# A change to a kernel

A Trainium2 kernel in Tile. Each change is traced through the code before it is run; then its result is given, and at the end why.

## The inputs

From the reference program:

~~~python
D_MODEL = 1024
BATCH = 1
SEQ = 1024
DEPTH = 1
GRID_W = 64
D_MIX = D_MODEL
D_CONV = D_MIX // 2
D_ATTN = D_MIX - D_CONV
HEAD_DIM = 64
N_HEADS = D_ATTN // HEAD_DIM
CONV_WIDTH = 31
NA_ROWS = 8
NA_COLS = 16
D_FF = -(-8 * D_MODEL // (3 * 256)) * 256
D_IN = 2 * D_CONV + 3 * D_ATTN
EPS = 1e-6
kernel_name = "hybrid_conformer_conv_neighbourhood_attn_block"
_drawn_inputs = setup_inputs
def setup_inputs(seed: int = 0) -> dict:
    key = jax.random.key(seed)
    ks = jax.random.split(key, 16)
    f32 = jnp.float32
    n = lambda k, shape, s: (jax.random.normal(k, shape, f32) * s).astype(f32)
    return {
        "x": n(ks[0], (BATCH, SEQ, D_MODEL), 1.0),
        "norm1_g": 1.0 + n(ks[1], (DEPTH, D_MODEL), 0.02),
        "w_in": n(ks[2], (DEPTH, D_MODEL, D_IN), D_MODEL ** -0.5),
        "q_norm_g": 1.0 + n(ks[3], (DEPTH, HEAD_DIM), 0.02),
        "k_norm_g": 1.0 + n(ks[4], (DEPTH, HEAD_DIM), 0.02),
        "rpb": n(ks[5], (DEPTH, N_HEADS, 2 * NA_ROWS - 1, 2 * NA_COLS - 1), 0.1),
        "dw_kernel": n(ks[6], (DEPTH, CONV_WIDTH, D_CONV), CONV_WIDTH ** -0.5),
        "dw_bias": n(ks[7], (DEPTH, D_CONV), 0.02),
        "conv_ln_g": 1.0 + n(ks[8], (DEPTH, D_CONV), 0.02),
        "conv_ln_b": n(ks[9], (DEPTH, D_CONV), 0.02),
        "w_out": n(ks[10], (DEPTH, D_MIX, D_MODEL), D_MIX ** -0.5),
        "norm2_g": 1.0 + n(ks[11], (DEPTH, D_MODEL), 0.02),
        "w_gate": n(ks[12], (DEPTH, D_MODEL, D_FF), D_MODEL ** -0.5),
        "w_up": n(ks[13], (DEPTH, D_MODEL, D_FF), D_MODEL ** -0.5),
        "w_down": n(ks[14], (DEPTH, D_FF, D_MODEL), D_FF ** -0.5),
    }
def setup_inputs(seed=0):
    import zlib
    import numpy as np
    out = dict(_drawn_inputs(seed))
    spreads = {}
    factors = {'norm1_g': 5.151,
     'q_norm_g': 8.0,
     'k_norm_g': 8.0,
     'rpb': 5.783,
     'dw_bias': 11.391,
     'conv_ln_g': 19.796,
     'conv_ln_b': 19.197,
     'norm2_g': 4.093}
    for name, (base, spread) in spreads.items():
        noise = np.random.default_rng([zlib.crc32(name.encode()), seed]).standard_normal(out[name].shape)
        drawn = base * np.exp(spread * noise) if base else spread * noise
        out[name] = __import__('jax').numpy.asarray(drawn.astype(out[name].dtype))
    for name, factor in factors.items():
        out[name] = (out[name] * factor).astype(out[name].dtype)
    return out
~~~

## The kernel

This version passes the check below. Parts that the changes do not touch are left out, as marked.

~~~python
import numpy as np
import concourse.bass as bass
import concourse.tile as tile
from concourse import bacc, bass_utils, mybir
F32 = mybir.dt.float32
F32R = mybir.dt.float32r
AF = mybir.ActivationFunctionType
OP = mybir.AluOpType
PSUM = bass.MemoryType.PSUM
P = 128
D = 1024
S = 1024
KB = D // P
DC = 512
NH = 8
HD = 64
CW = 31
FF = 2816
FB = FF // P
EPS = 1e-6
NEG = -1e30
GW = 64
AR = 12
SIDE = (16, 17, 18, 19, 20, 21, 22)
WIN = ((0, 24, 8), (8, 32, 0), (24, 32, 0), (40, 24, 0))
# ... lines 26 to 56 left out
def body(tc, a):
    from contextlib import ExitStack
    with ExitStack() as ctx:
        build(ctx, tc, a)
def build(ctx, tc, a):
    nc = tc.nc
    pe, act, dve, pool = nc.tensor, nc.scalar, nc.vector, nc.gpsimd
    sb = ctx.enter_context(tc.tile_pool(name="sb", bufs=1))
    ps = ctx.enter_context(tc.tile_pool(name="ps", bufs=1, space=PSUM))
    ctx.enter_context(tc.manual_schedule())
    dr = ctx.enter_context(tc.tile_pool(name="dr", bufs=1, space=bass.MemoryType.DRAM))
    def T(tag, shape, bufs, name, dt=F32):
        return sb.tile(shape, dt, tag=tag, bufs=bufs, name=name)
    def G(name, dt=F32):
        return T("G", [P, 1024], 25, name, dt)
    def R(name):
        return T("R", [P, 1024], 3, name)
    def H(name, dt=F32):
        return T("H", [P, 4096], 6, name, dt)
    def ST(name, dt=F32):
        return T("st", [P, 512], 5, name, dt)
    def SM(name, n=8):
        return T("sm", [P, 8], 16, name)[:, :n]
    def mm(name):
        return ps.tile([P, 512], F32, tag="mm", bufs=4, name=name)
    def tp(name):
        return ps.tile([P, 512], F32, tag="tp", bufs=2, name=name)
    def cv(name):
        return ps.tile([P, 1024], F32, tag="cv", bufs=1, name=name)
    def split(hi, lo, src, sub=(pool,)):
        act.copy(hi, src)
        n = src.shape[-1] // len(sub)
        for i, eng in enumerate(sub):
            sl = slice(i * n, (i + 1) * n)
            eng.tensor_tensor(*[w[..., sl] for w in (lo, src, hi.bitcast(F32))], OP.subtract)
    def mac(acc, l, r, start, stop):
        (lh, ll), (rh, rl) = l, r
        pe.matmul(acc, lh, rh, start=start, stop=False, skip_group_check=True)
        pe.matmul(acc, lh, rl, start=False, stop=False, skip_group_check=True)
        pe.matmul(acc, ll, rh, start=False, stop=stop, skip_group_check=True)
    def lr(w):
        return w[:, :512], w[:, 512:]
    woven = []
    def weave():
        if woven:
            woven.pop(0)()
    def unravel():
        while woven:
            weave()
    chunks, raws = [], {}
    pos = [0, 0]
    def want(src, name, dst, sub=(pool,)):
        chunks.append((src, name, dst, sub))
    def issue():
        if pos[0] < len(chunks):
            src, name, _, _ = chunks[pos[0]]
            if pos[0] not in raws:
                raws[pos[0]] = R(name + "r")
            d = raws[pos[0]]
            if len(src.shape) == 3:
                d = d.rearrange("p (k m) -> p k m", k=src.shape[1])
            sl = slice(512 if name == "wk0" else 0, None)
            nc.sync.dma_start(d[:, sl], src[:, sl])
            pos[0] += 1
    def take(n=1, ahead=True):
        for _ in range(n):
            i = pos[1]
            while pos[0] <= i:
                issue()
            _, _, dst, sub = chunks[i]
            hi, lo = dst()
            split(hi, lo, raws.pop(i), sub)
            pos[1] += 1
            if ahead and pos[0] < i + 4:
                issue()
    def take_parts(jobs, n=4, sub=pool):
        i = pos[1]
        hi, lo = chunks[i][2]()
        w = 1024 // n
        def part(o):
            sl = slice(o, o + w)
            split(hi[:, sl], lo[:, sl], raws[i][:, sl], (sub,))
            if o + w == 1024:
                raws.pop(i)
                issue()
        pos[1] += 1
        jobs.extend(lambda o=o: part(o) for o in range(0, 1024, w))
    def g_pair(name, into):
        def dst():
            hl = (G(name + "h", F32R), G(name + "l", F32R))
            into.append(hl)
            return hl
        return dst
# ... lines 150 to 160 left out
    def wo_dst(d, k0):
        def dst():
            if (d, k0 // 4) not in woq:
                woq[d, k0 // 4] = H(f"wo{d}{k0}", F32R)
            q = woq[d, k0 // 4]
            o = k0 % 4 * 1024
            hl = (q[:, o:o + 1024], q[:, o + 1024:o + 2048])
            for j in range(2):
                wo[d, k0 + j] = [w[:, j * 512:(j + 1) * 512] for w in hl]
            return hl
        return dst
# ... lines 172 to 177 left out
    FIRST, SECOND, ALL = slice(0, 256), slice(256, 512), slice(0, 512)
    def load_x(t):
        x_t[t] = G(f"x{t}")
        nc.sync.dma_start(x_t[t], a["x"][t * P:(t + 1) * P, :])
    def load_xt(h, kp, sl):
        if (h, kp) not in xr:
            xr[h, kp] = G(f"xt{h}{kp}").rearrange("p (k s) -> p k s", s=512)
        ks = slice(1, 2) if (h, kp, sl) == (0, 0, FIRST) else slice(0, 2)
        nc.sync.dma_start(xr[h, kp][:, ks, sl], a["xt"][h, kp][:, ks, sl])
# ... lines 187 to 215 left out
    t1 = [dr.tile([NH, 16, 15, ncol], F32, name=f"t1{ty}") for ty, ncol in enumerate((24, 32, 24))]
    tf = {(rh, ty): dr.tile([16, 8, NH, AR * t1[ty].shape[-1]], F32, name=f"tf{rh}{ty}")
          for rh in range(2) for ty in range(3)}
    def rstd_of(ss, scale, name):
        n = ss.shape[-1]
        sd = SM(name + "d", n)
        act.activation(sd, ss, AF.Sqrt, bias=eps, scale=scale)
        r = SM(name + "r", n)
        dve.reciprocal(r, sd)
        return r
    r1 = T("r1", [P, 8], 1, "r1")
    def h_split(h, k, sl):
        src, g = xr[h, k // 2][:, k % 2, sl], g1[:, k:k + 1]
        if (h, sl) == (0, FIRST) and k < 2:
            g = xa[:, 256 + k:257 + k]
            if k == 0:
                src = xa[:, :256]
        hi, lo = [w[:, k, sl] for w in hT[h]]
        act.activation(hi, src, AF.Copy, scale=g)
        dve.scalar_tensor_tensor(lo, src, g, hi.bitcast(F32), OP.mult, OP.subtract)
    def bn_sum(t, ss=None):
        st, mv = T("bn", [P, 2, 6], 2, f"sb{t}"), SM(f"sv{t}", 2)
        ss = SM(f"s1{t}", 1) if ss is None else ss
        for i in range(2):
            dve.bn_stats(st[:, i], x_t[t][:, i * 512:(i + 1) * 512])
        dve.bn_aggr(mv, st)
        dve.scalar_tensor_tensor(ss, mv[:, 0:1], mv[:, 0:1], mv[:, 1:2], OP.mult, OP.add)
        return ss, 1.0
    def sq_sum(t, ss=None):
        ss = SM(f"s1{t}", 1) if ss is None else ss
        act.activation(cv(f"j{t}"), x_t[t], AF.Square, accum_out=ss)
        return ss, 1.0 / D
    def stats1(t):
        root1(t, *(bn_sum if t % 2 else sq_sum)(t))
    def root1(t, ss, scale):
        n = ss.shape[-1]
        sd = SM(f"sd1{t}", n)
        act.activation(sd, ss, AF.Sqrt, bias=eps, scale=scale)
        dve.reciprocal(r1[:, t:t + n], sd)
    rb = []
    def r_rows(h):
        if not rb:
            rb.append(G("rb"))
        pt = tp(f"rb{h}")
        for i in range(4):
            pe.transpose(pt[:, i * P:(i + 1) * P], r1[:, 4 * h + i:4 * h + i + 1].to_broadcast([P, P]), ident)
        dve.tensor_copy(rb[0][:, h * 512:(h + 1) * 512], pt)
    def nat(n, t, bank=mm):
        z = bank(f"z{n}{t}")
        h, o = divmod(t * P, 512)
        for k in range(KB):
            mac(z, [q[:, k, o:o + P] for q in hT[h]],
                [q[:, (k % 2) * 512:(k % 2) * 512 + 512] for q in wn[n][k // 2]], k == 0, k == KB - 1)
            weave()
        return z
    u = []
    def span(t):
        lo, hi = max(0, 15 - t), min(S, S + 15 - t)
        return slice(lo, hi), slice(lo + t - 15, hi + t - 15)
# ... lines 275 to 312 left out
    def side():
        next(sides, None)
    conv = conv_taps()
    def pump(n):
        for _ in range(n):
            if not next(conv, False):
                return
# ... lines 320 to 333 left out
    def head_scale(n, t, z, sd):
        r = SM(f"r{n}{t}")
        dve.reciprocal(r, sd)
        zn = ST(f"zn{n}{t}")
        dve.scalar_tensor_tensor(zn.rearrange("p (h d) -> p h d", d=HD), z.rearrange("p (h d) -> p h d", d=HD),
                                 r1[:, t:t + 1], r[:, :, None].to_broadcast([P, NH, HD]), OP.mult, OP.mult)
        return zn
    def head_T(n, t, zn):
        pt = tp(f"zt{n}{t}")
        for c in range(4):
            pe.transpose(pt[:, c * P:(c + 1) * P], zn[:, c * P:(c + 1) * P], ident)
        if n == 0:
            q5 = qT.rearrange("p c (h b j i) -> p c h b j i", h=2, b=4, j=16)
            p5 = pt.rearrange("p (c i b j) -> p c i b j", c=4, i=2, j=16)
            for i in range(2):
                act.activation(q5[:, :, t // 4, :, :, 2 * (t % 4) + i], p5[:, :, i], AF.Copy, scale=qgs)
        else:
            act.activation(kT[:, :, t * P:(t + 1) * P], pt.rearrange("p (c s) -> p c s", s=P), AF.Copy, scale=kg)
    vd = dr.tile([S, 512], F32, name="vd")
    def value_out(t, z):
        vs = ST(f"vs{t}")
        act.activation(vs, z, AF.Copy, scale=r1[:, t:t + 1])
        nc.scalar.dma_start(vd[t * P:(t + 1) * P, :], vs)
    pend = []
    def step(post=None, n_taps=4):
        todo = pend[:]
        pend.clear()
        if post is not None:
            pend.append(post)
        behind()
        for f in todo:
            f(n_taps)
        if not todo:
            pump(n_taps)
        side()
    def head_post(n, t, z, lag=7):
        def f(n_taps):
            sd = head_sq(n, t, z)
            pump(2 + {(1, 5): 3, (0, 1): 2}.get((n, t), 0))
            zn = head_scale(n, t, z, sd)
            pump(1)
            woven.extend([lambda: None] * lag)
            woven.append(lambda: head_T(n, t, zn))
        return f
    def glu_step(c, h, part, accs, extra=None):
        acc = accs[part] = mm(f"gl{c}{h}{part}")
        w = [q.rearrange("p (k m) -> p k m", m=P) for q in wag[1 - part, c][0]]
# ... lines 381 to 385 left out
        def gate(n_taps):
            sg = accs["sg"] = ST(f"sg{c}{h}")
            row = rb[0][:, h * 512:(h + 1) * 512]
            dve.tensor_tensor(sg, acc, row, OP.mult)
            act.activation(sg, sg, AF.Sigmoid)
            pump(2 if (c, h) == (1, 0) else 1)
            dve.tensor_tensor(sg, sg, row, OP.mult)
            pump(n_taps - 2)
        def val(n_taps):
            if h == 0:
                u.append([G(f"u{c}"), False])
            dve.tensor_tensor(u[c][0][:, h * 512:(h + 1) * 512], acc, accs["sg"], OP.mult)
            u[c][1] = h == 1
            pump(3)
# ... lines 400 to 404 left out
        def fill1(ty):
            n = 15 * t1[ty].shape[-1]
            nc.sync.dma_start(t1[ty].rearrange("h j u b -> (h j) (u b)"), neg[:, :n])
        def fill2(rh, ty):
            n = 3 * AR * t1[ty].shape[-1] if ty != 1 else 2 * AR * 32
            for o in range(0, NH * AR * t1[ty].shape[-1], n):
                w = min(n, NH * AR * t1[ty].shape[-1] - o)
                nc.sync.dma_start(tf[rh, ty].rearrange("j i h c -> (j i) (h c)")[:, o:o + w], neg[:, :w])
        def run(ty, j):
            b0, shift = ((max(j - 8, 0), 15), (j, 7), (min(j, 8), 7))[ty]
            o = b0 - j + shift
            nc.sync.dma_start(t1[ty][:, j, :, b0:b0 + 16], a["rpb"][:, :, o:o + 16])
        def rows_of(rh, ty, i):
            ncol = t1[ty].shape[-1]
            a0 = max(i - 4, 0) if rh == 0 else min(i, 4)
            u0 = a0 - i + (7 if rh == 0 else 3)
            nc.sync.dma_start(tf[rh, ty][:, i, :, a0 * ncol:(a0 + 8) * ncol],
                              t1[ty][:, :, u0:u0 + 8, :].rearrange("h j u b -> j h (u b)"))
# ... lines 423 to 431 left out
    def behind(n=6):
        for _ in range(n):
            if aside_dma:
                aside_dma.pop(0)()
    def project(n, t, post):
        z = nat(n, t)
        step(post(n, t, z))
    zs = [mm(f"z1{t}") for t in range(4)]
    def four(kp, js, ts):
        for j, t in ((j, t) for j in js for t in ts):
            k = 2 * kp + j
            mac(zs[t], [q[:, k, t * P:(t + 1) * P] for q in hT[0]],
                [q[:, j * 512:(j + 1) * 512] for q in wn[1][kp]], k == 0, k == KB - 1)
    def first_two(j):
        for part in range(2):
            for t in range(2):
                hi, lo = [q[:, j, t * P:(t + 1) * P] for q in hT[0]]
                wh, wl = [q[:, j * 512:(j + 1) * 512] for q in wn[1][0]]
                if part == 0:
                    pe.matmul(zs[t], hi, wh, start=j == 0, stop=False, skip_group_check=True)
                    pe.matmul(zs[t], lo, wh, start=False, stop=False, skip_group_check=True)
                else:
                    pe.matmul(zs[t], hi, wl, start=False, stop=False, skip_group_check=True)
# ... lines 455 to 490 left out
    for at_, k in zip((3, 4, 6, 7), range(4)):
# ... lines 492 to 522 left out
    def table(rh, ty):
        n = AR * t1[ty].shape[-1]
        src = tf[rh, ty].rearrange("j i h c -> (j i) (h c)")
        if rh == 0 and ty == 0:
            parts = [(G(f"tab{k}")[:, :n * min(3, NH - 3 * k)], 3 * k) for k in range(3)]
        else:
            parts = [(H(f"tab{rh}{ty}")[:, :NH * n], 0)]
        heads = []
        for w, h0 in parts:
            nc.sync.dma_start(w, src[:, h0 * n:h0 * n + w.shape[-1]])
            heads += [w[:, o:o + n] for o in range(0, w.shape[-1], n)]
        return heads
    vwt, vw = {}, {}
    def load_vw(cb, *gs):
        c0, ncol, _ = WIN[cb]
        if gs[0] % 2 == 0:
            vwt[cb, gs[0] // 2] = G(f"vw{cb}{gs[0]}").rearrange("p (g d) -> p g d", d=512)
        w = vwt[cb, gs[0] // 2]
        for r in range(4):
            nc.sync.dma_start(w[r * ncol:(r + 1) * ncol, gs[0] % 2:gs[-1] % 2 + 1, :],
                              vd.rearrange("(g r c) d -> r c g d", r=4, c=GW)[r, c0:c0 + ncol, gs[0]:gs[-1] + 1, :])
        for g in gs:
            vw[cb, g] = w[:4 * ncol, g % 2, :]
    k4 = kT.rearrange("p c (r w) -> p c r w", w=GW)
    order = [(rh, cb) for cb in (0, 3, 1, 2) for rh in range(2)]
    tab, et, es, pTs, os_, at, sums, pp, mx, cvs = {}, {}, {}, {}, {}, {}, {}, {}, {}, {}
    def score_mm(i):
# ... lines 550 to 555 left out
        for hh in range(2):
            s = (mm(f"s{i}{hh}") if s2 is None else lr(s2)[hh])[:, :AR * ncol]
            pe.matmul(s, qT[hh * HD:(hh + 1) * HD, hp, t * P:(t + 1) * P],
                      k4[hh * HD:(hh + 1) * HD, hp, rh * 4:rh * 4 + AR, c0:c0 + ncol], start=True, stop=True)
            out.append(s)
        return out
    def score_max(i, hh, s):
        s_, hp = divmod(i, 4)
        rh, cb = order[s_]
        if i not in es:
            et[i] = G(f"e{i}").rearrange("p (h n) -> p h n", h=2)
            es[i] = et[i][:, :, :AR * WIN[cb][1]]
            sums[i] = SM(f"rs{i}", 2)
        mx[i, hh] = SM(f"mx{i}{hh}", 1)
        dve.tensor_tensor_reduce(out=es[i][:, hh], in0=s[hh], in1=tab[rh, cb][2 * hp + hh], scale=-1.0,
                                 scalar=3.0e38, op0=OP.add, op1=OP.min, accum_out=mx[i, hh])
    def score_exp(i, hh):
        e = es[i][:, hh]
        act.activation(e, e, AF.Exp, bias=mx.pop((i, hh)), scale=-1.0, accum_out=sums[i][:, hh:hh + 1])
    def both(i, s):
        for hh in range(2):
            score_max(i, hh, s)
            score_exp(i, hh)
    def score_norm(i):
        rs = sums.pop(i)
        dve.reciprocal(rs, rs)
        for hh in range(2):
            pool.tensor_scalar(es[i][:, hh], es[i][:, hh], rs[:, hh:hh + 1], 1.0, op0=OP.mult, op1=OP.mult)
    def flip(i):
        s_, hp = divmod(i, 4)
        m = 4 * WIN[order[s_][1]][1]
        if i % 2 == 0:
            cvs[i] = cv(f"p{i}")
        pp[i] = lr(cvs[i]) if i % 2 == 0 else [mm(f"p{i}{hh}") for hh in range(2)]
        for hh, pt in enumerate(pp[i]):
            for g in range(3):
                pe.transpose(pt[:m, g * P:(g + 1) * P], es[i][:, hh, g * m:(g + 1) * m], ident)
    def flip_out(i, hh=None):
        m = 4 * WIN[order[i // 4][1]][1]
        w = et[i][:m, :, :384]
        pTs[i] = [w[:, h].rearrange("p (n q) -> p n q", q=P) for h in range(2)]
        if hh is None:
            dve.tensor_copy(w, cvs[i].rearrange("p (h n) -> p h n", h=2)[:m, :, :384])
        else:
            act.copy(w[:, hh], pp[i][hh][:m, :384])
    def weigh(i):
        s_, hp = divmod(i, 4)
        rh, cb = order[s_]
        if hp == 0:
            os_[s_] = tp(f"o{s_}").rearrange("p (c q) -> p c q", c=4)
        for g in range(3):
            for hh in range(2):
                c = (2 * hp + hh) * HD
                pe.matmul(os_[s_][hh * HD:(hh + 1) * HD, hp], vw[cb, rh + g][:, c:c + HD], pTs[i][hh][:, g],
                          start=g == 0, stop=g == 2)
    def evac_hi(s_):
        rh, cb = order[s_]
        if rh == 0:
            at[cb] = [G(f"at{cb}{w}", F32R).rearrange("p (c t q) -> p c t q", c=4, t=2) for w in range(2)]
        act.copy(at[cb][0][:, :, rh], os_[s_])
    def evac_lo(s_, cs=slice(0, 4)):
        rh, cb = order[s_]
        hi, lo = [w[:, cs, rh] for w in at[cb]]
        dve.tensor_tensor(lo, os_[s_][:, cs], hi.bitcast(F32), OP.subtract)
    def value(t):
        z = nat(2, t, mm if t < 6 else tp)
        step(lambda n_taps: (value_out(t, z), pump(n_taps)))
    jobs = []
    def load_window(cb):
        load_vw(cb, 0, 1)
        load_vw(cb, 2, 3)
# ... lines 627 to 648 left out
    def second():
        both(2, score_mm(2))
        score_norm(2)
# ... lines 652 to 658 left out
    xd = dr.tile([S, D], F32, name="xd")
    cm, x2, xn = [], {}, {}
    def lhs(k, t):
        if k < 4:
            return [w[:, k, t * P:(t + 1) * P] for w in cm]
        return [w[:, k - 4, t // 4, :] for w in at[t % 4]]
    def proj(t, d, acc, ks):
        for k in ks:
            mac(acc, lhs(k, t), wo[d, k], k == 4, k == 3)
            weave()
    def conv_T(t):
        y = cv(f"y{t}")[:, :512] if t in (0, 3) else tp(f"y{t}")
        for c in range(4):
            pe.transpose(y[:, c * P:(c + 1) * P], u[c][0][:, t * P:(t + 1) * P], ident)
        return y
    cs = {}
    def conv_stats(t, y):
        st6, mv, sd = SM(f"bs{t}", 6), SM(f"bm{t}", 2), SM(f"bd{t}", 1)
        dve.bn_stats(st6, y)
        dve.bn_aggr(mv, st6)
        act.activation(sd, mv[:, 1:2], AF.Sqrt, bias=eps)
        cs[t] = y, mv, sd
        if 1 <= t <= 4:
            conv_scale(t - 1)
        if t >= 4:
            conv_scale(t)
# ... lines 685 to 697 left out
    def conv_silu(h, c):
        y = tp(f"z{h}{c}")
        for i in range(4):
            pe.transpose(y[:, i * P:(i + 1) * P], xh[4 * h + i][:, c * P:(c + 1) * P], ident)
        act.activation(y, y, AF.Silu, bias=lnb[:, c:c + 1], scale=lng[:, c:c + 1])
        hi, lo = [w[:, c, h * 512:(h + 1) * 512].rearrange("p (b j i) -> p b j i", b=4, j=16) for w in cm]
        split(hi, lo, y.rearrange("p (i b j) -> p b j i", b=4, j=16), (dve,))
    def rows(ap, t):
        rh, cb = divmod(t, 4)
        return ap.rearrange("(h i w) d -> h w i d", h=2, w=GW)[rh, cb * 16:cb * 16 + 16, :, :]
    def load_x2(t):
        x2[t] = G(f"x2{t}")
        nc.sync.dma_start(x2[t], rows(a["x"], t))
    def resid(t, d, acc):
        dve.tensor_tensor(x2[t][:, d * 512:(d + 1) * 512], acc, x2[t][:, d * 512:(d + 1) * 512], OP.add)
    acc0, xh = [], []
    def attn_half(t):
        acc0.append(mm(f"pj{t}"))
        proj(t, 0, acc0[t], range(4, 8))
    def fill(*ks):
        if not acc0:
            act.activation(warm, eps, AF.Sqrt)
            acc0.append(mm("pj0"))
        proj(0, 0, acc0[0], ks)
# ... lines 722 to 782 left out
    attn_half(3)
    cc = cv("pj45")
    acc0 += [cc[:, :512], cc[:, 512:]]
    proj(4, 0, acc0[4], range(4, 8))
# ... lines 787 to 798 left out
                    weave()
        for t in ts:
            resid(t, 0, acc0[t])
    for t in range(6, 8):
        load_x2(t)
        acc0.append(mm(f"pj{t}"))
        proj(t, 0, acc0[t], (4, 5, 6, 7, 0, 1, 2, 3))
        take(2)
        resid(t, 0, acc0[t])
    sd2 = {}
    def norm2(t):
        nc.sync.dma_start(xd[t * P:(t + 1) * P, :], x2[t])
        ss = SM(f"s2{t}", 1)
        act.activation(cv(f"jk{t}"), x2[t], AF.Square, accum_out=ss)
        sd2[t] = SM(f"r2{t}d", 1)
        act.activation(sd2[t], ss, AF.Sqrt, bias=eps, scale=1.0 / D)
    def norm2_out(t):
        r = SM(f"r2{t}r", 1)
        dve.reciprocal(r, sd2[t])
        xn[t] = G(f"xn{t}")
        dve.scalar_tensor_tensor(xn[t], x2[t], r, g2b, OP.mult, OP.mult)
    HK, QF, I0 = KB // 2, FB // 2, 6
    raw_gu, top, tsum = {}, {}, {}
    def load_gu(i, j):
        if i < FB:
            raw_gu[i, j] = R(f"gu{i}{j}")
            nc.sync.dma_start(raw_gu[i, j], a["gu"][ms[i], j])
    def t_sums(i, ns):
        (b11, b21), (b12, b22) = lr(raw_gu[i, 0]), lr(raw_gu[i, 1])
        for n in ns:
            if n in (1, 3):
                tsum[i, n // 2] = G(f"ts{i}{n}")
            o = lr(tsum[i, (n - 1) // 2])[(n - 1) % 2]
            l, r = ((b12, b11), (b22, lr(tsum[i, 0])[0]), (b22, b12), (b21, lr(tsum[i, 0])[1]))[n - 1]
            dve.tensor_tensor(o, l, r, OP.subtract)
    ORDER = ("m1", "m6", "m2", "m5", "m7", "m3", "m4")
    ms = [m + h * QF for m in range(QF) for h in range(2)]
    products = [(i, p) for p in ("m1", "m2", "m6", "m5", "m7", "m4", "m3") for i in range(2)]
    PARTS = {"m1": {-7: ("P1", "P6"), -5: ("P2", "P5", "P7"), -3: ("P3", "P4")}, "m2": {-1: ("P1", "P6"), 0: ("P2", "P5", "P7"), 2: ("P3", "P4")}}
    products += [(i, p) for i in range(2, FB) for p in ORDER if i < I0 or p not in PARTS]
    starts = {i: products.index((i, "m6")) for i in range(I0, FB, 2)}
    parts_at = {n0 + o: (m, i, g) for i, n0 in starts.items() for m, at_ in PARTS.items() for o, g in at_.items()}
    LEAD = {"load": 3, "P1": 1, "P6": 1, "P7": 1, "P4": 1}
    tasks = [(n, ip) for n, ip in enumerate(products)]
    for n, (m, i, g) in parts_at.items():
        tasks += [(n - LEAD[q] - 0.5, (m, i, q)) for q in (("load",) if "P1" in g else ()) + g if q in LEAD]
    tasks.sort(key=lambda w: w[0])
    quad, raw4, sum4 = {}, {}, {}
    def prep_part(m, i, p):
        j, o = (m, i), 512 * (m == "m2")
        if p == "load":
            raw4[j] = G(f"qr{i}{m}")
            for b in range(2):
                nc.sync.dma_start(raw4[j][:, b * 512:(b + 1) * 512], a["gu"][ms[i + b], 0][:, o:o + 512])
            return
        w = raw4[j]
        w11, w12, w21, w22 = [w[:, o:o + 256] for o in range(0, 1024, 256)]
        if p == "P1":
            quad[j, 0] = lr(G(f"qa{i}{m}", F32R))
            split(*quad[j, 0], w[:, :512], (pool,))
        elif p == "P6":
            sum4[j] = G(f"qs{i}{m}")
            s1, s2, s3, s4 = [sum4[j][:, o:o + 256] for o in range(0, 1024, 256)]
            for o, l, r, op in ((s1, w21, w22, OP.add), (s2, s1, w11, OP.subtract),
                                (s3, w11, w21, OP.subtract), (s4, w12, s2, OP.subtract)):
                dve.tensor_tensor(o, l, r, op)
            quad[j, 1] = lr(G(f"qb{i}{m}", F32R))
            split(*quad[j, 1], sum4[j][:, :512], (pool,))
        elif p == "P7":
            quad[j, 2] = lr(G(f"qc{i}{m}", F32R))
            split(*quad[j, 2], sum4[j][:, 512:], (pool,))
        else:
# ... lines 871 to 873 left out
    tok_raw, tok4, tmp4, pair_sl = {}, {}, {}, [None]
    def quarter_of(m, q):
        k, c = divmod(q, 2)
        k = 2 * k + HK * (m == "m2")
        return [w[:, k:k + 2, c * 256:c * 256 + 256] for w in h2]
    def tok_full(m, q):
        if (m, q // 2) not in tok_raw:
            tok_raw[m, q // 2] = G(f"qt{m}{q // 2}").rearrange("p (c k s) -> p c k s", c=2, s=256)
        hi, lo = quarter_of(m, q)
        pool.tensor_tensor(tok_raw[m, q // 2][:, q % 2], hi.bitcast(F32), lo.bitcast(F32), OP.add)
    def tok_sum(m, n):
        x11, x12, x21, x22 = [tok_raw[m, g][:, c] for g in range(2) for c in range(2)]
        o, l, r = {1: (x11, x12, x11), 3: (x12, x22, x12), 2: (x22, x22, x11), 4: (x21, x21, x22)}[n]
        dve.tensor_tensor(o, l, r, OP.subtract)
    def tok_split(m, n):
        g, c = {1: (0, 0), 2: (1, 1), 3: (0, 1), 4: (1, 0)}[n]
        if n == 4:
            tok4[m, n] = quarter_of(m, 1)
        else:
            t = G(f"qT{n}{m}", F32R).rearrange("p (w k s) -> p w k s", w=2, s=256)
            tok4[m, n] = [t[:, 0], t[:, 1]]
        split(*tok4[m, n], tok_raw[m, g][:, c], (pool,))
    TOK = {12: (tok_full, "m1", 0), 13: (tok_full, "m1", 1), 15: (tok_full, "m1", 3), 17: (tok_full, "m1", 2),
           18: (tok_sum, "m1", 1), 19: (tok_sum, "m1", 3), 20: (tok_sum, "m1", 2), 21: (tok_sum, "m1", 4),
           22: (tok_split, "m1", 2), 24: (tok_split, "m1", 1), 25: (tok_split, "m1", 3), 36: (tok_split, "m1", 4),
           26: (tok_full, "m2", 0), 27: (tok_full, "m2", 1), 28: (tok_full, "m2", 3), 29: (tok_full, "m2", 2),
           30: (tok_sum, "m2", 1), 31: (tok_sum, "m2", 3), 32: (tok_sum, "m2", 2), 33: (tok_sum, "m2", 4),
           34: (tok_split, "m2", 2), 37: (tok_split, "m2", 1), 39: (tok_split, "m2", 3), 40: (tok_split, "m2", 4)}
    def part(m, i, p):
        j = (m, i)
        if p == "P1":
            tmp4[j] = ST(f"qu{i}{m}"), {}
        t, banks = tmp4[j]
        w = {"P1": 0, "P2": 0, "P6": 1, "P5": 1, "P3": 1}.get(p, 2)
        if p in ("P1", "P6", "P7"):
            banks[w] = (tp if w == 2 else mm)(f"q{i}{w}{m}")
        acc = banks[w][:, :256]
        q, h = {"P1": (0, 0), "P2": (0, 1), "P5": (1, 0), "P6": (1, 1), "P7": (2, 0), "P3": (2, 1), "P4": (3, 0)}[p]
        l = [w[:, h * 256:h * 256 + 256] for w in quad[j, q]]
        n = {"P5": 1, "P6": 2, "P7": 3, "P4": 4}.get(p)
        r = tok4[m, n] if n else quarter_of(m, {"P1": 0, "P2": 2, "P3": 3}[p])
        for k in range(2):
            mac(acc, [w[:, k * P:(k + 1) * P] for w in l], [w[:, k] for w in r],
                k == 0 and p in ("P1", "P6", "P7"), k == 1)
        c1, u = t[:, :256], t[:, 256:]
        if p == "P2":
            if m == "m1":
                gt[i], gt[i + 1] = G(f"g{i}"), G(f"g{i + 1}")
            else:
                sl[i], sl[i + 1] = lr(cv(f"sl{i}"))
        to = gt if m == "m1" else sl
        o = {"P2": lambda: to[i][:, :256], "P3": lambda: to[i][:, 256:512], "P4": lambda: to[i + 1][:, :256],
             "P5": lambda: to[i + 1][:, 256:512], "P7": lambda: to[i + 1][:, 256:512], "P1": lambda: c1,
             "P6": lambda: u}[p]()
        r = gt[i + 1][:, 768:] if m == "m2" else o
        if p in ("P1", "P2"):
            act.copy(o, acc)
        else:
            dve.tensor_tensor(r if p == "P5" else o, acc, {"P4": u, "P7": r}.get(p, c1), OP.add)
        if m == "m2" and p in ("P3", "P4"):
            b = i + (p == "P4")
            dve.tensor_tensor(sl[b], sl[b], gt[b][:, :512], OP.add)
            act.activation(sl[b], sl[b], AF.Silu)
    def prep(n=1, upto=None):
        while tasks and (n > 0 if upto is None else tasks[0][0] <= upto):
            n -= 1
            job = tasks.pop(0)[1]
            if len(job) == 3:
                prep_part(*job)
                continue
            i, p = job
            if i < 2:
                if i == 1 and p in ("m6", "m5"):
                    t_sums(i, (1, 2) if p == "m6" else (3, 4))
            elif p == ("m1" if i < I0 else "m6"):
                t_sums(i, (1, 2))
            elif p == ("m6" if i < I0 else "m5"):
                t_sums(i, (3, 4))
            b = {"m1": (0, 0), "m2": (0, 1), "m3": (1, 1)}.get(p)
            m = {"m5": 0, "m6": 1, "m7": 2, "m4": 3}.get(p)
            src = lr(raw_gu[i, b[0]])[b[1]] if b else lr(tsum[i, m // 2])[m % 2]
            top[i, p] = lr(G(f"t{i}{p}", F32R))
            split(*top[i, p], src, (dve,) if i < 2 and p in ("m1", "m2", "m6", "m5") else (pool,))
            if (i, p) == (0, "m2"):
                load_gu(1, 1)
            if (i, p) == (1, "m5"):
                load_gu(2, 0)
            if (i, p) == (0, "m3"):
                load_gu(2, 1)
            if (i, p) == (1, "m3"):
                load_gu(3, 0)
            if i > 1 and p == ("m2" if i < I0 else "m5"):
                load_gu(i + 1, 1)
            if i > 1 and p == "m3":
                load_gu(i + 2, 0)
    h2 = []
    sn, sop = {}, {}
    def s_sum(t, ns, eng):
        (x11, x12), (x21, x22) = lr(xn[t]), lr(xn[t + 4])
        for n in ns:
            if n == 1:
                sn[t] = G(f"sn{t}")
            s1, s2 = lr(sn[t])
            o, l, r, op = ((s1, x21, x22, OP.add), (s2, s1, x11, OP.subtract),
                           (x21, x11, x21, OP.subtract), (x12, x12, s2, OP.subtract))[n - 1]
            eng.tensor_tensor(o, l, r, op)
    def s_rows(n, t):
        return {"S1": lambda: sn[t][:, :512], "S2": lambda: sn[t][:, 512:], "S3": lambda: xn[t + 4][:, :512],
                "S4": lambda: xn[t][:, 512:], "A22": lambda: xn[t + 4][:, 512:]}[n]()
    def s_T(n, kb):
        if kb == 0:
            if n == "S4":
                q = [lr(G(f"S4{i}", F32R)) for i in range(HK)]
                sop[n] = [[w[h] for w in q] for h in range(2)]
            else:
                q = H(n, F32R).rearrange("p (w k s) -> p w k s", w=2, s=512)
                sop[n] = [[q[:, h, i] for i in range(HK)] for h in range(2)]
                sop[n, "all"] = [q[:, h] for h in range(2)]
        two = kb == 2 and n != "S2"
        pt = cv("sp") if two or (n, kb) == ("S2", 2) else tp("sq")
        for j in range(1 + two):
            for t in range(4):
# ... lines 996 to 999 left out
        else:
            for j in range(1 + two):
                split(sop[n][0][kb + j], sop[n][1][kb + j], lr(pt)[j] if kb == 2 else pt, (dve,))
    def s_weave(n):
        skip = lambda: None
        parts = [lambda kb=kb: s_T(n, kb) for kb in range(4 if n == "S2" else 3)]
        woven.extend([skip, skip, skip, skip, parts[0], parts[1], prep, lambda: (parts[2](), parts[3]())] if n == "S2" else
                     [parts[0], skip, parts[1], skip, parts[2]])
# ... lines 1008 to 1013 left out
    for t in (2, 3):
        beside[t][5] = [lambda t=t: t_sums(0, (2 * t - 3, 2 * t - 2))]
    for kb, (t, at_) in enumerate(((4, 7), (5, 1), (5, 3), (5, 7), (6, 1), (6, 3), (6, 7), (7, 1))):
        beside[t].setdefault(at_, []).append(lambda kb=kb: t2_one(kb))
    for t in range(3):
        beside[t + 5].setdefault(6, []).append(lambda t=t: s_sum(t, (1, 2), dve))
    def t2_one(kb):
        pt = tp(f"t20{kb}")
        for i in range(4):
            pe.transpose(pt[:, i * P:(i + 1) * P], xn[i][:, kb * P:(kb + 1) * P], ident)
        split(h2[0][:, kb, :512], h2[1][:, kb, :512], pt, (dve,))
    for t in range(8):
        for n in range(KB):
            woven.append(lambda fs=beside.get(t, {}).get(n, ()): [f() for f in fs])
        acc = mm(f"pk{t}")
        proj(t, 1, acc, (4, 5, 6, 7, 0, 1, 2, 3))
        unravel()
        resid(t, 1, acc)
        norm2(t)
        if t in (3, 4, 5, 6):
            prep()
    sop["A11"], sop["A12"] = ([[w[:, o + k] for k in range(HK)] for w in h2] for o in (0, HK))
    sd = dr.tile([QF, P, 7 * 512], F32, name="sd")
    LEFT = {"m1": "A11", "m2": "A12", "m3": "S4", "m4": "A22", "m5": "S1", "m6": "S2", "m7": "S3"}
    gt, bank, sl, u2, late = {}, {}, {}, {}, []
    def product(i, p):
        w = {"m1": "A", "m2": "A", "m7": "D", "m4": "D"}.get(p, "B")
        if p in ("m1", "m6", "m7"):
            bank[i, w] = (tp if w == "D" and i > 1 else mm)(f"{w}{i}")
        acc, (th, tl), s = bank[i, w], top.pop((i, p)), sop[LEFT[p]]
        for k in range(HK):
            mac(acc, [q[:, k * P:(k + 1) * P] for q in (th, tl)], [s[h][k] for h in range(2)],
                k == 0 and p in ("m1", "m6", "m7"), k == HK - 1)
            weave()
        return acc
    def evac(i, p, acc):
        if p == "m1":
            gt[i] = G(f"g{i}")
        l, r = lr(gt[i])
        if p == "m1":
            (act.copy if i else dve.tensor_copy)(l, acc)
        elif p == "m6":
            u2[i] = ST(f"u2{i}")
            dve.tensor_tensor(u2[i], acc, l, OP.add)
        elif p == "m2":
            sl[i] = ST(f"sl{i}") if i < 2 else acc
            act.activation(sl[i], acc, AF.Silu)
        elif p == "m5":
            dve.tensor_tensor(r, acc, l, OP.add)
        elif p == "m7":
            dve.tensor_tensor(r, acc, r, OP.add)
        elif p == "m3":
            dve.tensor_tensor(l, acc, l, OP.add)
            dve.tensor_tensor(l, sl[i], l, OP.mult)
            keep(i, 0, l)
        else:
            dve.tensor_tensor(acc, acc, u2[i], OP.add)
            act.activation(acc, acc, AF.Silu)
            def f():
                dve.tensor_tensor(r, acc, r, OP.mult)
                keep(i, 1, r)
            late.append(f)
    kept = {}
    def keep(i, j, w):
        k, h = divmod(i, 2)
        kept[h, j] = w
        if (j, h) != (1, 0):
            c = {(0, 0): 4, (0, 1): 5, (1, 1): 6}[j, h]
            nc.sync.dma_start(sd[k][:, c * 512:(c + 1) * 512], w)
        seen.add((i, j))
        if all((2 * k + hh, jj) in seen for hh in range(2) for jj in range(2)):
            g11, g21, g12, g22 = kept[0, 0], kept[0, 1], kept[1, 0], kept[1, 1]
            q = [G(f"sd{k}{n}") for n in range(2)]
            (s1, s2), (s3, s4) = lr(q[0]), lr(q[1])
            def f(n):
                o, x, y, op = ((s1, g21, g22, OP.add), (s2, s1, g11, OP.subtract),
                               (s3, g11, g21, OP.subtract), (s4, g12, s2, OP.subtract))[n]
                dve.tensor_tensor(o, x, y, op)
                if n in (1, 3):
                    nc.sync.dma_start(sd[k][:, n // 2 * 1024:n // 2 * 1024 + 1024], q[n // 2])
            extra.extend(lambda n=n: f(n) for n in range(4))
    seen, extra = set(), []
    SEQ = ("m1", "m2", "m6", "m5", "m7", "m3", "m4")
    COL = {"m1": 4, "m2": 5, "m6": 1, "m5": 0, "m7": 2, "m3": 3, "m4": 6}
    items = [(p, k) for p in SEQ for k in range(QF)]
    wd, sraw, blk, t2, ops, om = {}, {}, {}, {}, {}, {}
    def load_wd(k, h):
        if k not in wd:
            wd[k] = G(f"wd{k}")
        nc.sync.dma_start(wd[k][:, h * 512:(h + 1) * 512], a["wd"][k, :, h * 512:(h + 1) * 512])
    def load_item(n):
        if n >= len(items):
            return
        p, k = items[n]
        if n % 2 == 0:
            sraw[n // 2] = R(f"sr{n}")
        w = lr(sraw[n // 2])[n % 2]
        nc.sync.dma_start(w, sd[k][:, COL[p] * 512:(COL[p] + 1) * 512])
        if p == "m1":
            load_wd(k, 0)
        if p == "m2":
            load_wd(k + QF, 0)
            load_wd(k, 1)
        if p == "m6":
            load_wd(k + QF, 1)
    def t2_at(k):
        if 0 not in t2:
            t2[0] = H("t2")
        return (t2[0] if k < 8 else om["m1"])[:, k % 8 * 512:k % 8 * 512 + 512]
    def prep_item(n):
        if n >= len(items):
            return
        p, k = items[n]
        load_item(n + 4)
        if n % 2 == 0:
            blk[n // 2] = H(f"op{n}", F32R).rearrange("p (n w s) -> p n w s", n=2, s=512)
        q = blk[n // 2][:, n % 2]
        w1, w2 = wd[k], wd.get(k + QF)
        if p == "m2":
            dve.tensor_tensor(w1[:, :512], w1[:, 512:], w1[:, :512], OP.subtract)
        if p == "m6":
            dve.tensor_tensor(t2_at(k), w2[:, 512:], w1[:, :512], OP.subtract)
        if p == "m7":
            dve.tensor_tensor(w1[:, 512:], w2[:, 512:], w1[:, 512:], OP.subtract)
        if p == "m4":
            dve.tensor_tensor(w2[:, :512], w2[:, :512], t2_at(k), OP.subtract)
        src = {"m1": lambda: w1[:, :512], "m2": lambda: w2[:, :512], "m3": lambda: w2[:, 512:],
               "m4": lambda: w2[:, :512], "m5": lambda: w1[:, :512], "m7": lambda: w1[:, 512:],
               "m6": lambda: t2_at(k)}[p]()
        split(q[:, 0], q[:, 1], lr(sraw[n // 2])[n % 2], (dve,))
        split(q[:, 2], q[:, 3], src, (dve,))
        ops[n] = q
    n_prep = [0]
    def prep_items(n):
        for _ in range(n):
            prep_item(n_prep[0])
            n_prep[0] += 1
    NEXT = {"m2": "S2", "m6": "S1", "m5": "S3", "m7": "A22", "m4": "S4"}
    for n, (i, p) in enumerate(products):
        if i == 0 and p in NEXT:
            s_weave(NEXT[p])
        acc = product(i, p)
        for t in {3: (0, 1, 2, 3), 6: (4,), 7: (5,), 8: (6,), 9: (7,)}.get(n, ()):
            s_sum(t % 4, (3 + t // 4,), pool)
        evac(i, p, acc)
        if n == 0:
            norm2_out(7)
            act.activation(warm, eps, AF.Silu)
            s_sum(3, (1, 2), dve)
        if late and p != "m4":
            late.pop(0)()
        if extra and p in ("m2", "m5", "m7", "m6", "m3")[:4 if i < I0 else 5]:
            extra.pop(0)()
        if n in parts_at:
            m, i0, g = parts_at[n]
            for q in g:
                part(m, i0, q)
        if n < 6:
            prep({3: 2, 5: 3}.get(n, 0))
        else:
            prep(upto=n + 4)
        if n in TOK:
            TOK[n][0](*TOK[n][1:])
        if i == FB - 1 and p == "m5":
            for q in range(4):
                load_item(q)
        if i == FB - 1 and p in ("m7", "m3", "m4"):
            prep_items(1 + (p == "m7"))
    while late:
        late.pop(0)()
    while extra:
        extra.pop(0)()
    GA = [mm(f"A{t}d") for t in range(4)]
    GB = [tp("B0d"), tp("B1d"), *lr(cv("B2d"))]
    res = {}
    def load_res(p, t):
        tok, d = {"m2": (0, 0), "m3": (0, 1), "m4": (1, 0), "m7": (1, 1)}[p]
        res[p, t] = ST(f"res{p}{t}")
        nc.sync.dma_start(res[p, t], xd[(4 * tok + t) * P:(4 * tok + t + 1) * P, d * 512:(d + 1) * 512])
    def store(p, t, w, queue=None, o=0):
        tok, d = {"m2": (0, 0), "m3": (0, 1), "m4": (1, 0), "m7": (1, 1)}[p]
        o += d * 512
        (queue or (nc.scalar if p == "m4" else nc.sync)).dma_start(
            rows(a["out"], 4 * tok + t)[:, :, o:o + w.shape[-1]], w)
    def quarter(w, o, t):
        return w[:, o + t * 512:o + t * 512 + 512]
    def finish(p, t):
        acc = (GA if p in ("m1", "m2", "m7", "m4") else GB)[t]
        if p == "m1":
            if t == 0:
                om["m1"] = H("om1")
            (dve.tensor_copy, act.copy)[t % 2](quarter(om["m1"], 2048, t), acc)
        elif p == "m2":
            dve.tensor_tensor(res[p, t], acc, res[p, t], OP.add)
            store(p, t, res[p, t])
        elif p == "m6":
            if t == 0:
                om["u"] = H("ou")
            dve.tensor_tensor(quarter(om["u"], 0, t), acc, quarter(om["m1"], 2048, t), OP.add)
        elif p == "m5":
            dve.tensor_tensor(quarter(om["u"], 2048, t), acc, quarter(om["m1"], 2048, t), OP.add)
        else:
            w = {"m7": quarter(om["u"], 2048, t), "m3": quarter(om["m1"], 2048, t), "m4": quarter(om["u"], 0, t)}[p]
            dve.tensor_tensor(w, acc, w, OP.add)
            if (p, t) != (SEQ[-1], 3):
                store(p, t, w)
    def add_res(p, t):
        w = {"m7": quarter(om["u"], 2048, t), "m3": quarter(om["m1"], 2048, t), "m4": quarter(om["u"], 0, t)}[p]
        pool.tensor_tensor(w, w, res[p, t], OP.add)
    def down(n, t):
        p, k = items[n]
        acc, q = (GA if p in ("m1", "m2", "m7", "m4") else GB)[t], ops[n]
        mac(acc, [q[:, h, t * P:(t + 1) * P] for h in range(2)], [q[:, 2 + h] for h in range(2)],
            k == 0 and p in ("m1", "m6", "m7"), k == QF - 1)
    for s, p in enumerate(SEQ):
        for k in range(QF - 2):
            n = s * QF + k
            for t in range(4):
                down(n, t)
            prep_items(1)
            if p == "m2" and k < 4:
                load_res(p, k)
            for q, at_, k0 in (("m7", "m7", 0), ("m4", "m7", 4), ("m3", "m3", 0)):
                if p == at_ and 0 <= k - k0 < 4:
                    load_res(q, k - k0)
                if p == at_ and 0 <= k - k0 - 2 < 4:
                    add_res(q, k - k0 - 2)
        for ts in ((0,), (1,), (2,)) if p == SEQ[-1] else ((0,), (1,), (2, 3)):
            for t in ts:
                for k in (QF - 2, QF - 1):
                    down(s * QF + k, t)
            for t in ts:
                finish(p, t)
            if 1 in ts or 3 in ts:
                prep_items(1)
            if p == "m7" and 0 in ts:
                add_res("m4", 3)
            if p == SEQ[-1] and 1 in ts:
                finish(p, 3)
    for half in range(2):
        acc, cols = GB[half][:, :256], slice(half * 256, half * 256 + 256)
        for k in (QF - 2, QF - 1):
            q = ops[(len(SEQ) - 1) * QF + k]
            mac(acc, [q[:, h, 3 * P:] for h in range(2)], [q[:, 2 + h, cols] for h in range(2)], k == QF - 2, k == QF - 1)
        w = quarter(om["u"], 0, 3)[:, cols]
        dve.tensor_tensor(w, acc, w, OP.add)
        store(SEQ[-1], 3, w, (nc.scalar, nc.sync)[half], half * 256)
def kernel(**inputs):
    arrays = layout(inputs)
    nc = bacc.Bacc("TRN2", target_bir_lowering=False, num_devices=1, dynamic_dma_scratch_size=64)
    aps, ins = {}, {}
    for k, v in arrays.items():
        ins[f"in_{k}"] = v
        aps[k] = nc.dram_tensor(f"in_{k}", v.shape, mybir.dt.from_np(v.dtype), kind="ExternalInput").ap()
    aps["out"] = nc.dram_tensor("out_0_dram", (S, D), F32, kind="ExternalOutput").ap()
    with tile.TileContext(nc) as tc:
        body(tc, aps)
    r = bass_utils.run_bass_kernel_spmd(nc, [ins], core_ids=[0])
    return r.results[0]["out_0_dram"][None]
~~~

## The check

Each version is built for the chip and then run in the instruction-level simulator with its race detector on. The run must end, and the outputs must be finite and agree with the reference within bounds. A version can fail by a data race, a semaphore race, a deadlock, NaN or inf, wrong values, a read of memory that it has not written, or a refusal by the build. The simulator fills memory that was never written with NaN and refuses most reads of bytes that still belong to an earlier tile. Tile gives a tile its slot at its first write; tiles of one tag take their slots in the order in which the code first writes them, while other ready work may be reordered; a deadlock over slots is found when the kernel is built.

## Change 1, to the kernel above

~~~diff
--- before.py
+++ after.py
@@ -817,7 +817,7 @@
         dve.reciprocal(r, sd2[t])
         xn[t] = G(f"xn{t}")
         dve.scalar_tensor_tensor(xn[t], x2[t], r, g2b, OP.mult, OP.mult)
-    HK, QF, I0 = KB // 2, FB // 2, 6
+    HK, QF = KB // 2, FB // 2
     raw_gu, top, tsum = {}, {}, {}
     def load_gu(i, j):
         if i < FB:
@@ -835,9 +835,14 @@
     ms = [m + h * QF for m in range(QF) for h in range(2)]
     products = [(i, p) for p in ("m1", "m2", "m6", "m5", "m7", "m4", "m3") for i in range(2)]
     PARTS = {"m1": {-7: ("P1", "P6"), -5: ("P2", "P5", "P7"), -3: ("P3", "P4")}, "m2": {-1: ("P1", "P6"), 0: ("P2", "P5", "P7"), 2: ("P3", "P4")}}
-    products += [(i, p) for i in range(2, FB) for p in ORDER if i < I0 or p not in PARTS]
-    starts = {i: products.index((i, "m6")) for i in range(I0, FB, 2)}
-    parts_at = {n0 + o: (m, i, g) for i, n0 in starts.items() for m, at_ in PARTS.items() for o, g in at_.items()}
+    FIRST_I = {"m1": 6, "m2": 8}
+    parted = lambda i, p: i >= FIRST_I.get(p, FB)
+    products += [(i, p) for i in range(2, FB) for p in ORDER if not parted(i, p)]
+    starts = {i: products.index((i, "m6")) for i in range(2, FB, 2)}
+    parts_at = {n0 + o: (m, i, g) for i, n0 in starts.items() for m, at_ in PARTS.items() if parted(i, m)
+                for o, g in at_.items()}
+    n0 = starts[FB - 2]
+    parts_at.update({n0 + 2: ("m2", FB - 2, ("P3",)), n0 + 5: ("m2", FB - 2, ("P4",))})
     LEAD = {"load": 3, "P1": 1, "P6": 1, "P7": 1, "P4": 1}
     tasks = [(n, ip) for n, ip in enumerate(products)]
     for n, (m, i, g) in parts_at.items():
@@ -893,12 +898,12 @@
             t = G(f"qT{n}{m}", F32R).rearrange("p (w k s) -> p w k s", w=2, s=256)
             tok4[m, n] = [t[:, 0], t[:, 1]]
         split(*tok4[m, n], tok_raw[m, g][:, c], (pool,))
-    TOK = {12: (tok_full, "m1", 0), 13: (tok_full, "m1", 1), 15: (tok_full, "m1", 3), 17: (tok_full, "m1", 2),
-           18: (tok_sum, "m1", 1), 19: (tok_sum, "m1", 3), 20: (tok_sum, "m1", 2), 21: (tok_sum, "m1", 4),
-           22: (tok_split, "m1", 2), 24: (tok_split, "m1", 1), 25: (tok_split, "m1", 3), 36: (tok_split, "m1", 4),
-           26: (tok_full, "m2", 0), 27: (tok_full, "m2", 1), 28: (tok_full, "m2", 3), 29: (tok_full, "m2", 2),
-           30: (tok_sum, "m2", 1), 31: (tok_sum, "m2", 3), 32: (tok_sum, "m2", 2), 33: (tok_sum, "m2", 4),
-           34: (tok_split, "m2", 2), 37: (tok_split, "m2", 1), 39: (tok_split, "m2", 3), 40: (tok_split, "m2", 4)}
+    TOK = {12: (tok_full, "m1", 0), 14: (tok_full, "m1", 1), 16: (tok_full, "m1", 3), 18: (tok_full, "m1", 2),
+           19: (tok_sum, "m1", 1), 20: (tok_sum, "m1", 3), 21: (tok_sum, "m1", 2), 22: (tok_sum, "m1", 4),
+           24: (tok_split, "m1", 2), 27: (tok_split, "m1", 1), 30: (tok_split, "m1", 3), 36: (tok_split, "m1", 4),
+           31: (tok_full, "m2", 0), 33: (tok_full, "m2", 1), 38: (tok_full, "m2", 3), 40: (tok_full, "m2", 2),
+           41: (tok_sum, "m2", 1), 42: (tok_sum, "m2", 3), 43: (tok_sum, "m2", 2), 44: (tok_sum, "m2", 4),
+           46: (tok_split, "m2", 2), 48: (tok_split, "m2", 1), 50: (tok_split, "m2", 3), 51: (tok_split, "m2", 4)}
     def part(m, i, p):
         j = (m, i)
         if p == "P1":
@@ -945,9 +950,9 @@
             if i < 2:
                 if i == 1 and p in ("m6", "m5"):
                     t_sums(i, (1, 2) if p == "m6" else (3, 4))
-            elif p == ("m1" if i < I0 else "m6"):
+            elif p == ("m6" if parted(i, "m1") else "m1"):
                 t_sums(i, (1, 2))
-            elif p == ("m6" if i < I0 else "m5"):
+            elif p == ("m5" if parted(i, "m1") else "m6"):
                 t_sums(i, (3, 4))
             b = {"m1": (0, 0), "m2": (0, 1), "m3": (1, 1)}.get(p)
             m = {"m5": 0, "m6": 1, "m7": 2, "m4": 3}.get(p)
@@ -962,7 +967,7 @@
                 load_gu(2, 1)
             if (i, p) == (1, "m3"):
                 load_gu(3, 0)
-            if i > 1 and p == ("m2" if i < I0 else "m5"):
+            if i > 1 and p == ("m5" if parted(i, "m1") else "m2"):
                 load_gu(i + 1, 1)
             if i > 1 and p == "m3":
                 load_gu(i + 2, 0)
@@ -1038,12 +1043,18 @@
     gt, bank, sl, u2, late = {}, {}, {}, {}, []
     def product(i, p):
         w = {"m1": "A", "m2": "A", "m7": "D", "m4": "D"}.get(p, "B")
-        if p in ("m1", "m6", "m7"):
+        alone = p == "m2" and parted(i, "m1")
+        first = p in ("m1", "m6", "m7") or alone
+        if alone:
+            if i % 2 == 0:
+                pair_sl[0] = lr(cv(f"A{i}"))
+            bank[i, w] = pair_sl[0][i % 2]
+        elif first:
             bank[i, w] = (tp if w == "D" and i > 1 else mm)(f"{w}{i}")
         acc, (th, tl), s = bank[i, w], top.pop((i, p)), sop[LEFT[p]]
         for k in range(HK):
             mac(acc, [q[:, k * P:(k + 1) * P] for q in (th, tl)], [s[h][k] for h in range(2)],
-                k == 0 and p in ("m1", "m6", "m7"), k == HK - 1)
+                k == 0 and first, k == HK - 1)
             weave()
         return acc
     def evac(i, p, acc):
@@ -1057,6 +1068,8 @@
             dve.tensor_tensor(u2[i], acc, l, OP.add)
         elif p == "m2":
             sl[i] = ST(f"sl{i}") if i < 2 else acc
+            if parted(i, "m1"):
+                dve.tensor_tensor(acc, acc, l, OP.add)
             act.activation(sl[i], acc, AF.Silu)
         elif p == "m5":
             dve.tensor_tensor(r, acc, l, OP.add)
@@ -1162,7 +1175,7 @@
             s_sum(3, (1, 2), dve)
         if late and p != "m4":
             late.pop(0)()
-        if extra and p in ("m2", "m5", "m7", "m6", "m3")[:4 if i < I0 else 5]:
+        if extra and p in ("m2", "m5", "m7", "m6", "m3")[:5 if parted(i, "m2") else 4]:
             extra.pop(0)()
         if n in parts_at:
             m, i0, g = parts_at[n]
~~~

### Trace

1. The hunks, in order.
 - `I0` disappears from `HK, QF`.
 - `FIRST_I` and `parted` replace it. Products m1 become quartered parts from i=6, m2 only from i=8. `starts` covers i=2..20, and the last m2 part splits into P3 at n0+2 and P4 at n0+5.
 - `TOK` gets new indices (tag G tiles `qt*`, `qT*`, and the in-place quarter of `h2`).
 - `prep` conditions for `t_sums` and `load_gu` (tags G, R) use `parted`.
 - `product` gives a lone m2 a half of `cv` (two PSUM banks) with its own start.
 - `evac` adds `l` into that bank before Silu.
 - The `extra` gate uses `parted(i, "m2")`.

2. Indices. The first 14 products are 0..13. i=2..5 have seven each: 14..41, with (5,m1) at 35. i=6: m6 42, m2 43, m5 44, m7 45, m3 46, m4 47. i=7: 48..53, m2 at 49. i=8..21 have five each: 54..123. Starts: 6→42, 8→54, 10→64, ..., 20→114. m1 parts: 35/37/39, then 47/49/51, 57/59/61. m2 parts: 53/54/56, 63/64/66, ..., 113/114/116 plus 119. Does a key collide in `parts_at`? 56 and 57 are neighbours and distinct; 116 is overwritten on purpose by ("P3",); 119 is otherwise unused. None is lost.

3. Are the token operands ready, and is `h2` overwritten too early? m1: P6 at 35 reads `tok4[m1,2]` (24); P5, P7 at 37 read 1 (27) and 3 (30); P4 at 39 reads 4 (36). m2: P6 at 53 (46); P5, P7 at 54 (48, 50); P4 at 56 (51). `tok4[m, n] = quarter_of(m, 1)` overwrites part of A11 at 36, after (5,m1) at 35; part of A12 at 51, after (7,m2) at 49. `tok_full` m2,1 reads that quarter at 33. Closed by these numbers.

4. Sums. m1 fulls are 12, 14, 16, 18, sums 19..22 in order 1, 3, 2, 4, as before. m2 fulls are 31, 33, 38, 40, sums 41..44, splits 46 onward. Every raw quarter is written before `tok_sum` reads it.

5. The lone m2. For i=6, `pair_sl[0] = lr(cv("A6"))`, half 0; i=7 takes half 1. `k == 0 and first` starts each half, one 2 KiB bank, so the clear described on the Trainium skill's PSUM page does not reach the other half. Previously m2 accumulated onto m1 in bank A; now `dve.tensor_tensor(acc, acc, l, OP.add)` supplies m1. Is `l` still pure m1? `gt[6]`, `gt[7]` have `:512` filled by the m1 parts by n=39; `evac` changes `l` only in m3 (46, 52). The m2 evacuations are at 43, 49. One PSUM input and one SBUF input with fp32 PSUM output is legal on VectorE.

6. The single `cv` slot. The earlier "sp" tiles belong to the weaves of the i=0,1 products. A6 is last read by (7,m3) at 52; `cv("sl8")` is first written at P2, n=54. sl8 ends at (9,m3)=62, sl10 starts at 64. sl20 starts at 114 and ends at 122, before GB. No overlap.

7. mm (4) and tp (2). At 36: A5, q0, q1, B5 make four mm banks. At 47..51: B6 or B7 plus two. At 53/54: q0, q1, B8. tp at 51: `q2` of (8,m1) and D7; D6 went with the `late` call at 48. At 114..119: q2 of (20,m2) with D20 (116..118, late at 119); D21 is at 121, after P4 at 119. Both fit.

8. The split end. P3 at 116 completes `sl[20]` before (20,m3) at 117. P4 at 119 reads `u` of the ST tile, bank 2 (open since P7 at 114) and quad 3, whose task is at 117.5. It completes `sl[21]` before (21,m3) at 122. `gt[21][:, :512]` is still m1 there. `h2` is read until 119; the first `H("op0")` is written at 121. Of the u2 and `qu` tiles, ST holds at most u2 of two i values and one or two `qu` tiles, below five.

9. R slots. For i=6, `t_sums(1,2)` runs at m6, then the m2 split, then `t_sums(3,4)` at m5 and `load_gu(7, 1)`. The m2 read of `raw_gu[6,0]` precedes that load, so the third slot frees. `load_gu(8, 0)` comes at m3, after the last read of `raw_gu[6,1]`. The same holds for i=7.

10. G has 25 slots; the tightest point is prep at n=50 (tasks up to 54). Live: S4 4; tok4 m1 3; tok4 m2 2; tok_raw m2 2; gt 6..9 4; qc of (8,m1) 1; qa, qb, qc and raw of (8,m2) 4; raw of (10,m1) 1; tops 51..53 3; tsum[8,0] 1; top (8,m6) 1. That is 26 in code order. Is it a deadlock?

11. The ACT copy into top (8,m6) would wait for a release. PE can go on: product 51 reads a ready top, takes free tp bank D7, and frees its G slot; then P3 at 51 frees qc. Neither needs an ACT instruction behind the stalled copy: their evacuation predecessors are earlier DVE work. The following `tok_split(m2, 3)` would make 27, served by the qc release, after which tok_raw m2,0 goes. No cycle appears.

12. The count is above 25, so it needs checking against the earlier version. There at n=38: S4 4, tok4 m1 3, tok4 m2 2 (34, 37), tok_raw m2 2 (until 39, 40), gt 4..7 4, qc 1, (6,m2) quads and raw 4, raw of (8,m1) 1 (41.5), tops 39..41 3, tsum 1, top (6,m6) 1: also 26, and it built. A code-order overrun of one is therefore evidently not always fatal. The new part is the further tile at 50, with the releases of step 11 to serve it. Whether quad 3 takes a G tile is in the left-out lines of `prep_part`; it would shift both counts alike.

13. G around 42..45, with extras. `late` of (5,m4) pops at 42, extras run at 42, 43, 44, 45 (m6, m2, m5, m7, all in `[:4]`). At 44, at most: S4 4, tok4 m1 3, tok_raw m2 2, tops 4, (8,m1) raw/qa/qb/qc/sum 5, gt 4..7 4, sd tiles 2, tsum 1: 25. For i=8, `[:5]` admits m3, so extras finish at 57. All `kept` pairs drain before the next pair completes.

14. Forecast. No fault in values, initialisation or operands was found. The riskiest new accesses are the G allocations at n=50, closed by PE releasing slots through product 51 and P3 at 51, and the in-place split at 51, closed by (7,m2) at 49. The remaining doubt is the slot behaviour of the builder at that point. A pass is expected.

Verdict before the run: it passes the check (chance of passing: 82 in 100).

### Result

The version passed the check. It also gave the right result on a Trainium2 chip.

## Why change 1 passed

A near version deadlocked:

~~~text
DeadlockException: Deadlock detected!
Tile gu71_5008 (needed by I-5009, InstDMACopy from kernel.py::825) is waiting for a slot of tag 'R' of pool 'sb' (bufs=3); all of that tag's slots are held by gu60_4736, gu61_4835, gu70_4912.
If the tiles on a line above must be live at the same time, raise bufs= for their tag or give some of them another tag.
  line 1282, in kernel: with tile.TileContext(nc) as tc:
~~~

From that version to this one:

~~~diff
--- before.py
+++ after.py
@@ -968,5 +968,5 @@
             if (i, p) == (1, "m3"):
                 load_gu(3, 0)
-            if i > 1 and p == ("m5" if parted(i, "m2") else "m2"):
+            if i > 1 and p == ("m5" if parted(i, "m1") else "m2"):
                 load_gu(i + 1, 1)
             if i > 1 and p == "m3":
~~~

Items 6 and 7 are new mixtures: `FIRST_I = {"m1": 6, "m2": 8}` leaves them m2 as a product but not m1. Their `prep` order is m6, m2, m5, m7, m3, m4, with `t_sums(i, (3, 4))` at m5. Sum 4 reads `b21`, a half of `raw_gu[i, 0]`, so that R tile stays live until m5.

R has three slots. At i=6 they hold gu60, gu61 and gu70, the last loaded at m3 of i=5. The line `if i > 1 and p == ("m5" if parted(i, "m1") else "m2"):` puts `load_gu(7, 1)` after the sums and split of m5, when gu60 has had its last reader. (8, 0) follows the m3 split, the last reader of gu61.

The near version tests `parted(i, "m2")`, false for 6 and 7, so gu71 is requested at m2, before sum 4. Its message names gu71 waiting while gu60, gu61 and gu70 hold R. The builder found the cycle, so no program existed. The message does not print the edge that keeps the later sum from running; likely the manual order or a queue behind the stalled load.

The rule, from code and message: where the readers of the tiles that hold its slots can be stuck behind the stalled load, a three-slot tag's fourth load must follow the last read of one of those three tiles.

The trace in hindsight. The forecast was right. Step 9 decided it, placing `t_sums(3,4)` before the load, but its reason is false: "The m2 read of `raw_gu[6,0]` precedes that load, so the third slot frees". That read also precedes the load in the deadlocked version; the last reader is sum 4 at m5. Step 5 is false in "Previously m2 accumulated onto m1 in bank A": for i=6 and 7 the earlier code had no m2 product, only m2 parts summed into the `cv` halves `sl[i]`, to which m1 in `gt` was then added. Steps 10 to 12 recount to 26 against 25 G slots in both versions, resting on the left-out lines of `prep_part`; step 12 infers safety from the earlier build, and step 14 ranks this above the R load. The pass settles that G doubt.

To carry over. When one switch that marks a path is split into two, check each condition keyed on it against the last reader of the buffer it refills, for the items where the two switches differ.
